# A change to a kernel

A Trainium2 kernel in Tile. Each change is traced through the code before it is run; then its result is given, and at the end why.

## The inputs

From the reference program:

~~~python
D_MODEL = 1024
BATCH = 1
SEQ = 512
DEPTH = 2
RW_HEADS = 8
RW_HEAD_DIM = 64
RW_WIDTH = RW_HEADS * RW_HEAD_DIM
RW_DECAY_LORA = 64
RW_ICLR_LORA = 64
RW_GATE_LORA = 128
RW_COLS = 3 * RW_WIDTH + RW_DECAY_LORA + RW_ICLR_LORA + RW_GATE_LORA
RW_GN_EPS = 64e-5
DA_HEADS = 4
DA_HEAD_DIM = 64
DA_WIDTH = DA_HEADS * 2 * DA_HEAD_DIM
DA_COLS = 3 * DA_WIDTH
DA_BLOCK = 128
GD_HEADS = 4
GD_HEAD_DIM = 128
GD_WIDTH = GD_HEADS * GD_HEAD_DIM
GD_CONV = 4
GD_CHUNK = 64
GD_COLS = 3 * GD_WIDTH + 2 * GD_HEADS + GD_WIDTH
N_BRANCH = 3
BRANCH_WIDTH = 512
GATE_COLS = N_BRANCH * D_MODEL
IN_COLS = RW_COLS + DA_COLS + GD_COLS + GATE_COLS
D_FF = 2816
ALPHA = (2.0 * DEPTH) ** 0.25
BETA = (8.0 * DEPTH) ** -0.25
kernel_name = "hybrid_rwkv7_diffattn_gdn_macaron_deepnorm"
F32 = jnp.float32
~~~

The reference program's inputs, by name, type and shape:

~~~text
x: float32 [1, 512, 1024]
ffn1_w_in: float32 [2, 1024, 5632]
ffn1_w_out: float32 [2, 2816, 1024]
ln1_g: float32 [2, 1024]
ln1_b: float32 [2, 1024]
mix_w_in: float32 [2, 1024, 8456]
rw_shift_mu: float32 [2, 1792]
rw_w0: float32 [2, 512]
rw_w_up: float32 [2, 64, 512]
rw_a0: float32 [2, 512]
rw_a_up: float32 [2, 64, 512]
rw_g_up: float32 [2, 128, 512]
rw_k_k: float32 [2, 512]
rw_k_a: float32 [2, 512]
rw_r_k: float32 [2, 8, 64]
rw_ln_g: float32 [2, 512]
rw_ln_b: float32 [2, 512]
da_lam_q1: float32 [2, 64]
da_lam_k1: float32 [2, 64]
da_lam_q2: float32 [2, 64]
da_lam_k2: float32 [2, 64]
da_norm_g: float32 [2, 128]
gd_conv_w: float32 [2, 4, 1536]
gd_a_log: float32 [2, 4]
gd_dt_bias: float32 [2, 4]
gd_norm_g: float32 [2, 128]
mix_w_branch: float32 [2, 3, 512, 1024]
mix_w_out: float32 [2, 1024, 1024]
ln2_g: float32 [2, 1024]
ln2_b: float32 [2, 1024]
ffn2_w_in: float32 [2, 1024, 5632]
ffn2_w_out: float32 [2, 2816, 1024]
ln3_g: float32 [2, 1024]
ln3_b: float32 [2, 1024]
~~~

## The kernel

This version passes the check below. Parts that the changes do not touch are left out, as marked.

~~~python
import math
from collections import deque
from contextlib import ExitStack
import concourse.bass as bass
import concourse.tile as tile
from concourse import mybir
from concourse._compat import with_exitstack
F32 = mybir.dt.float32
F32R = mybir.dt.float32r
I32 = mybir.dt.int32
ACTF = mybir.ActivationFunctionType
ALU = mybir.AluOpType
AX = mybir.AxisListType
D = 1024
T = 512
NT = T // 128
# ... lines 17 to 32 left out
for _c in "RDRDRRDGGDGG":
    _n = "RDG".index(_c)
    ORDER.append((_n, sum(n == _n for n, _ in ORDER)))
UNIT_COLS = [lambda h: [128 * c for c in (h, 4 + h, 8 + h)],
             lambda h: [DA0 + 128 * c for c in (h, 4 + h, 8 + h)],
             lambda h: [GD0 + 128 * c for c in (4 + h, h, 8 + h)] + [GD0 + 1544 + 128 * h]]
EWF = 3
AB = 1
# ... lines 41 to 47 stand in the diff
T2B = 53
WRB = 4
WPB = 3
class Queue:
    def __init__(self, eng, cost, est):
        self.eng, self.cost, self.est, self.t = eng, cost, est, 0.0
        self.last, self.inorder = None, False
    def __getattr__(self, op):
# ... lines 56 to 67 left out
class Estimate:
# ... lines 69 to 94 left out
    def c_act(self, op, n, k):
        return 80 + n / 1.2 + (94 if any(hasattr(k.get(x), "tensor") for x in ("scale", "bias")) else 0)
# ... lines 97 to 113 left out
class Net:
    def __init__(self, ctx, tc, a):
# ... lines 116 to 127 left out
        self.ps = pool("ps", 8 - PJB, space=bass.MemoryType.PSUM)
        self.consts()
    def t2(self, shape=(128, 512), dt=F32, name="t2"):
        return self.t2p.tile(list(shape), dt, tag="t2", name=name)
    def psum(self, shape=(128, 512), name="ps"):
        return self.ps.tile(list(shape), F32, tag="ps", name=name)
    def sm(self, n, name, bufs=None):
        return self.smp.tile([128, n], F32, tag=name, name=name, bufs=bufs)
    def m128(self, name):
        return self.smp.tile([128, 128], F32, tag="m", name=name, bufs=12)
    def mm(self, out, lhsT, rhs, **kw):
        return self.nc.tensor.matmul(out, lhsT, rhs, **kw)
    def tr(self, out, in_, ident):
        return self.nc.tensor.transpose(out, in_, ident)
    def consts(self):
        nc, c = self.nc, self.const
        P = 128
        self.ones = c.tile([P, P], F32, name="ones")
        nc.gpsimd.memset(self.ones, 1.0)
        self.ident = c.tile([P, P], F32, name="ident")
        nc.gpsimd.affine_select(out=self.ident, in_=self.ones, pattern=[[-1, P]], compare_op=ALU.is_equal,
# ... lines 149 to 151 left out
    def more_consts(self):
        nc, c = self.nc, self.const
        P = 128
        def tri(name, sign, base):
            m = c.tile([P, P], F32, name=name)
            nc.gpsimd.affine_select(out=m, in_=self.ones, pattern=[[-sign, P]], compare_op=ALU.is_ge,
                                    fill=0.0, base=base, channel_multiplier=sign)
            return m
        self.m_gt = tri("m_gt", 1, -1)
        self.m_le = tri("m_le", -1, 0)
        self.r_gt, self.r_le = (c.tile([P, P], F32R, name=n) for n in ("r_gt", "r_le"))
        nc.gpsimd.tensor_copy(out=self.r_gt, in_=self.m_gt)
        nc.gpsimd.tensor_copy(out=self.r_le, in_=self.m_le)
        self.r_id = c.tile([P, P], F32R, name="r_id")
        nc.gpsimd.tensor_copy(out=self.r_id, in_=self.ident)
        self.neg = c.tile([P, 2, 2, P], F32R, name="neg")
        for i, m in enumerate((self.m_gt, self.m_le)):
# ... lines 169 to 180 stand in the diff
            for j in range(3):
                nc.gpsimd.affine_select(out=self.m3[r, j, :], in_=self.ones[r, 0:64], pattern=[[1, 64]],
                                        compare_op=ALU.is_ge, fill=0.0, base=-1 if j == 0 else 0, channel_multiplier=-1)
        self.bd = c.tile([P, P], F32, name="bd")
        nc.gpsimd.memset(self.bd, 0.0)
        nc.gpsimd.memset(self.bd[0:64, 0:64], 1.0)
        nc.gpsimd.memset(self.bd[64:128, 64:128], 1.0)
        self.r_bd = c.tile([P, P], F32R, name="r_bd")
        nc.gpsimd.tensor_copy(out=self.r_bd, in_=self.bd)
        b, nb = 16, P // 32
        self.lev = c.tile([P, P], F32, name="lev")
        nc.gpsimd.memset(self.lev, 0.0)
        v = self.lev.rearrange("p (n h b) -> p n h b", h=2, b=b)[:, :, 0, :]
        nc.gpsimd.memset(v, 1.0)
        nc.gpsimd.affine_select(out=v, in_=v, pattern=[[-2 * b, nb], [0, b]], compare_op=ALU.is_ge,
# ... lines 196 to 210 stand in the diff
        nc.gpsimd.affine_select(out=self.ndist, in_=self.ndist, pattern=[[-1, 512]], compare_op=ALU.is_ge,
                                fill=-1e30, base=384, channel_multiplier=1)
        self.mhalf = c.tile([P, 16], F32, name="mhalf")
        nc.gpsimd.memset(self.mhalf, -0.5)
    def bc(self, m, n):
        return m[:, None, :].to_broadcast([128, n, m.shape[-1]])
    def rsqrt(self, out, in_, scale, eps, n):
        nc = self.nc
        nc.vector.tensor_scalar(out=out, in0=in_, scalar1=scale, scalar2=eps, op0=ALU.mult, op1=ALU.add)
# ... lines 220 to 232 left out
    def ahead(self, n, split=True):
        while self.plan and self.plan[0] is not None and len(self.ready) + len(self.raw) < n + LOADED:
            self.raw.append(self.load(*self.plan.popleft()))
        while split and self.raw and len(self.ready) < n:
            self.ready.append(self.parts(*self.raw.popleft()))
    def load(self, src, nk):
        raw = self.wrp.tile([128, 1024], F32, tag="wr", name="wr")[:, 0:nk * src.shape[1]]
        self.nc.sync.dma_start(out=raw.rearrange("p (k c) -> p k c", k=nk), in_=src.rearrange("(k p) c -> p k c", p=128))
        return raw, nk
    def parts(self, raw, nk, early=False):
        nc = self.nc
        n = raw.shape[-1]
        if n == 32 * KD:
            raw = raw.rearrange("p (k c) -> p k c", k=nk)[:, :, 0:8]
            w = self.wp.tile([128, 1024], F32R, tag="wh", name="wab")[:, 0:16 * KD].rearrange("p (k c) -> p k c", k=nk)
            nc.scalar.copy(out=w[:, :, 0:8], in_=raw)
            nc.vector.tensor_tensor(out=w[:, :, 8:16], in0=raw, in1=w[:, :, 0:8].bitcast(F32), op=ALU.subtract)
            return [w[:, k, :] for k in range(nk)]
        if early:
            hi, lo = ([self.t2(dt=F32R, name="we") for _ in range(2)] for _ in range(2))
# ... lines 253 to 255 left out
        for i, (h, l) in enumerate(zip(hi, lo)):
            nc.scalar.copy(out=h, in_=raw[:, m * i:m * i + m])
            nc.vector.tensor_tensor(out=l, in0=raw[:, m * i:m * i + m], in1=h.bitcast(F32), op=ALU.subtract)
        return [[t.rearrange("p (k c) -> p k c", c=n // nk)[:, k, :] for t in ts for k in range(nk // len(ts))]
                for ts in (hi, lo)]
    def plan_col(self, wd, c0):
        (self.plan if self.nearly >= EARLY else self.first).append((wd[:, c0:c0 + 128], 8))
        self.nearly += 1
    def plan_out(self, wd, k0, n):
        for half in range(2):
            for kp in range(0, n, 2):
                self.plan.append((wd[(k0 + kp) * 128:(k0 + kp + 2) * 128, 512 * half:512 * half + 512], 2))
    def plan_ffn(self, w_in, w_out):
        self.nearly = 0
        for g0, g1 in GROUPS:
# ... lines 271 to 275 left out
            else:
                self.plan.append(None)
    def plan_mix(self, wm, wb, wo):
        self.nearly = 0
        for c0 in [128 * 12, 128 * 13]:
            self.plan_col(wm, c0)
        for i, (n, h) in enumerate(ORDER):
            if i == AB:
                self.plan.append((wm[:, GD0 + 1536:GD0 + 1568], 8))
# ... lines 285 to 300 left out
        self.mm(out, lh[0], rh[0], start=first, stop=False)
        self.mm(out, lh[0], rh[1], start=False, stop=False)
        self.mm(out, lh[1], rh[0], start=False, stop=last)
    def split(self, src, name, n=512):
# ... lines 305 to 307 left out
        nc.scalar.copy(out=hi, in_=src)
# ... lines 309 to 311 left out
    def halves(self, src, out, scale=1.0):
# ... lines 313 to 340 left out
    def ln(self, xt, lnp, short):
        nc = self.nc
        st = self.sm(12, "lnst")
# ... lines 344 to 347 left out
        rs = self.sm(2, "lnrs")
# ... lines 349 to 389 left out
    def early_proj(self, half):
        s = slice(256 * half, 256 * half + 256)
        for i, wc in enumerate(self.ew):
            if half == 0:
                self.early.append(self.ps.tile([128, 512], F32, tag="pj", name="pe", bufs=PJB))
# ... lines 395 to 400 left out
        for tt in (2, 3):
# ... lines 402 to 423 left out
    def out_acc(self, lhs, scale, acc):
        n = len(lhs)
        for half in range(2):
            ps = [self.psum(name="oa") for _ in range(NT)]
# ... lines 428 to 442 left out
    def out_last(self, lhs, scale, acc, g, b, out=None):
# ... lines 444 to 452 left out
        for tt in range(NT):
# ... lines 454 to 470 left out
    def seven_lhs(self, t, odd):
        TT = self.nc.vector.tensor_tensor
# ... lines 473 to 477 left out
        TT(out=r1[:, a], in0=t[:, b], in1=odd[:, b], op=ALU.add)
        TT(out=r1[:, b], in0=r1[:, a], in1=t[:, a], op=ALU.subtract)
        x3 = self.split(r1, "sa")
        TT(out=r2[:, a], in0=t[:, a], in1=t[:, b], op=ALU.subtract)
        TT(out=r2[:, b], in0=odd[:, a], in1=r1[:, b], op=ALU.subtract)
# ... lines 483 to 490 left out
    def seven_rhs(self, B):
        TT = self.nc.vector.tensor_tensor
# ... lines 493 to 522 left out
        bank = lambda tag, n: [self.ps.tile([128, 512], F32, tag=tag, name="oa", bufs=n) for _ in range(2)]
# ... lines 524 to 553 left out
    def ffn(self, w_out, g, b, out=None):
        nc = self.nc
        acc = [[None, None] for _ in range(NT)]
        for g0, g1 in GROUPS:
            hs = []
            seven = g1 <= SEVEN
            for j in range(g0, g1):
# ... lines 561 to 579 left out
                if seven and j == g0:
                    B = [self.seven_load(w_out, g0)]
# ... lines 582 to 591 left out
    def load_x(self, x):
# ... lines 593 to 604 left out
        for tt in (2, 3):
            load(tt)
            raw.append(self.load(*self.first.popleft()))
        p = self.psum(name="warm")
        for _ in range(5):
            self.mm(p[:, 0:128], self.ident, self.ident, start=True, stop=True)
        for tt in range(2):
# ... lines 612 to 616 left out
    def params(self, l):
        nc, a = self.nc, self.a
        rows = self.m128("rows")
# ... lines 620 to 637 left out
        pt = self.prm.tile([128, 128], F32, tag="pt", name="pt")
        nc.vector.tensor_copy(out=pt, in_=p)
        P = {k: (lambda c0: (lambda j=0: pt[:, c0 + j:c0 + j + 1]))(c) for k, c in col.items()}
# ... lines 641 to 643 left out
        def derive(name, src, cnt, s1, s2):
            nonlocal n
            c = col[src]
            nc.vector.tensor_scalar(out=dv[:, n:n + cnt], in0=pt[:, c:c + cnt], scalar1=s1, scalar2=s2,
                                    op0=ALU.mult, op1=ALU.add)
            P[name] = (lambda c0: (lambda j=0: dv[:, c0 + j:c0 + j + 1]))(n)
# ... lines 650 to 658 left out
        self.P = P
# ... lines 660 to 666 left out
        nc.scalar.copy(out=self.gup[0], in_=gup)
        nc.vector.tensor_tensor(out=self.gup[1], in0=gup, in1=self.gup[0].bitcast(F32), op=ALU.subtract)
        lq = self.t2((128, 4, 64), name="lq")
        for j, nm in enumerate(("lam_q1", "lam_q2", "lam_k1", "lam_k2")):
            nc.sync.dma_start(out=lq[:, j, :], in_=a["da_" + nm][l][None, :].to_broadcast([128, 64]))
        nc.vector.tensor_tensor(out=lq[:, 0:2, :], in0=lq[:, 0:2, :], in1=lq[:, 2:4, :], op=ALU.mult)
        ls = self.prm.tile([128, 3], F32, tag="ls", name="ls")
        nc.vector.tensor_reduce(out=ls[:, 0:2], in_=lq[:, 0:2, :], axis=AX.X, op=ALU.add)
        nc.scalar.activation(out=ls[:, 0:2], in_=ls[:, 0:2], func=ACTF.Exp)
        nc.vector.tensor_scalar(out=ls[:, 2:3], in0=ls[:, 1:2], scalar1=self.lam_init, scalar2=None, op0=ALU.subtract)
        nc.vector.tensor_tensor(out=ls[:, 2:3], in0=ls[:, 2:3], in1=ls[:, 0:1], op=ALU.subtract)
        self.nlam = ls[:, 2:3]
        self.dtb = self.prm.tile([128, 4], F32, tag="dtb", name="dtb")
        self.nea = self.prm.tile([128, 4], F32, tag="nea", name="nea")
        nc.sync.dma_start(out=self.dtb, in_=a["gd_dt_bias"][l][None, :].to_broadcast([128, 4]))
# ... lines 682 to 767 stand in the diff
        nc = self.nc
        t = self.t2(name="sh")
        nc.scalar.activation(out=t, in_=p, func=ACTF.Identity, scale=self.P["omu"](j))
        nc.vector.scalar_tensor_tensor(out=t[:, 1:T], in0=p[:, 0:T - 1], scalar=self.P["mu"](j), in1=t[:, 1:T],
                                       op0=ALU.mult, op1=ALU.add)
        return t
    def rw_col(self, j):
        return self.shift((yield from self.proj()), j)
    def rw_lora(self):
        nc = self.nc
        t = yield from self.rw_col(12)
        nc.scalar.activation(out=t[0:64, :], in_=t[0:64, :], func=ACTF.Tanh)
        self.wdad = self.twice(t, "wdad")
        t = yield from self.rw_col(13)
        nc.scalar.activation(out=t, in_=t, func=ACTF.Tanh, scale=0.5)
        nc.vector.tensor_scalar(out=t, in0=t, scalar1=0.5, scalar2=0.5, op0=ALU.mult, op1=ALU.add)
        self.gd = self.split(t, "gd")
    def tok4(self, src, name):
        p = self.psum(name="tk")
        for tt in range(NT):
            self.tr(p[:, 128 * tt:128 * tt + 128], src[:, 128 * tt:128 * tt + 128], self.ident)
        t = self.t2((128, 4, 128), name=name)
        self.nc.scalar.copy(out=t.rearrange("p a b -> p (a b)"), in_=p)
        return t
    def rw_pair(self, j, r, k, v):
        nc, P, t2 = self.nc, self.P, self.t2
        TT = nc.vector.tensor_tensor
        STT = nc.vector.scalar_tensor_tensor
        cw = -math.exp(-0.5) / 2
        cs = slice(128 * j, 128 * j + 128)
# ... lines 798 to 800 left out
        quad = lambda name: [t2((128, 2, 2, 128), name=name) for _ in range(2)]
        pw = self.psum(name="pw")
        self.mm64(pw, self.lora, self.wdad, 0, cs, slice(0, T))
        lw = t2(name="lw")
        nc.scalar.activation(out=lw, in_=pw, func=ACTF.Tanh, scale=0.5, bias=P["hw0"](j))
        nc.vector.tensor_scalar(out=lw, in0=lw, scalar1=cw, scalar2=cw, op0=ALU.mult, op1=ALU.add)
        AR = quad("AR")
        for h in range(2):
            nc.scalar.activation(out=AR[h][:, :, 0, :], in_=hv(k, h), func=ACTF.Identity, scale=P["k_k"](j))
        p = self.psum((128, 4, 128), "pkk")
        for tt in range(NT):
            self.tr(p[:, tt, :], AR[tt // 2][:, tt % 2, 0, :], self.ident)
        sq = t2(name="sq")
        nc.scalar.activation(out=sq, in_=p.rearrange("p t c -> p (t c)"), func=ACTF.Square)
        G = t2(name="G")
        for c in range(8):
            s = slice(64 * c, 64 * c + 64)
            nc.vector.tensor_tensor_scan(out=G[:, s], data0=self.ones[:, 0:64], data1=lw[:, s],
                                         initial=0.0, op0=ALU.mult, op1=ALU.add)
        VU, KB = ([t2((128, 4, 128), name=n) for _ in range(2)] for n in ("VU", "KB"))
        p = self.psum((128, 4, 128), "pv2")
        for tt in range(NT):
            self.tr(p[:, tt, :], v[:, 128 * tt:128 * tt + 128], self.ident)
        for q in range(2):
            qs = slice(64 * q, 64 * q + 64)
            nc.scalar.copy(out=VU[q][qs], in_=p[qs])
        yield
        pa = self.psum(name="pa")
        self.mm64(pa, self.lora, self.wdad, 1, cs, slice(0, T))
        ta = t2(name="ta")
        nc.scalar.activation(out=ta, in_=pa, func=ACTF.Tanh, scale=0.5, bias=P["ha0"](j))
        E = lw
        nc.scalar.activation(out=E, in_=G, func=ACTF.Exp)
        nc.scalar.activation(out=G, in_=G, func=ACTF.Exp, scale=-1.0)
        Ef = self.sm(8, "Ef", bufs=4)
        nc.gpsimd.tensor_copy(out=Ef, in_=c8(E)[:, :, 63])
        n2 = self.sm(8, "n2", bufs=4)
        nn2 = self.sm(8, "nn2", bufs=4)
        nc.vector.tensor_reduce(out=n2, in_=c8(sq), axis=AX.X, op=ALU.add)
        nc.vector.tensor_scalar(out=n2, in0=n2, scalar1=1e-6, scalar2=None, op0=ALU.add)
        nc.vector.reciprocal(out=n2, in_=n2)
        nc.vector.tensor_scalar(out=nn2, in0=n2, scalar1=-1.0, scalar2=None, op0=ALU.mult)
        be = t2(name="be")
        for h in range(2):
            STT(out=hv(be, h), in0=hv(ta, h), scalar=1.0, in1=AR[h][:, :, 0, :], op0=ALU.add, op1=ALU.mult)
        STT(out=be, in0=be, scalar=0.5, in1=G, op0=ALU.mult, op1=ALU.mult)
        nc.scalar.activation(out=ta, in_=ta, func=ACTF.Identity, scale=P["hka"](j), bias=P["oka"](j))
        TT(out=k, in0=k, in1=ta, op=ALU.mult)
        STT(out=sq, in0=r, scalar=P["r_k"](j), in1=k, op0=ALU.mult, op1=ALU.mult)
        kap = k
        nc.gpsimd.tensor_tensor(out=kap, in0=k, in1=G, op=ALU.mult)
        for h in range(2):
            TT(out=c4(AR[h][:, :, 0, :])[:, :, :, 1:64], in0=c4(AR[h][:, :, 0, :])[:, :, :, 1:64],
               in1=c4(hv(E, h))[:, :, :, 0:63], op=ALU.mult)
            nc.gpsimd.tensor_tensor(out=AR[h][:, :, 1, :], in0=hv(r, h), in1=hv(E, h), op=ALU.mult)
        yield
        pb = self.psum(name="pb")
        for i, t in enumerate(self.split(sq, "sq")):
# ... lines 859 to 876 stand in the diff
        for tt in range(NT):
            self.tr(p[:, tt, :], kap[:, 128 * tt:128 * tt + 128], self.ident)
        for q in range(2):
            qs = slice(64 * q, 64 * q + 64)
            nc.scalar.copy(out=KB[q][qs], in_=p[qs])
        p = self.psum((128, 4, 128), "pb")
        for tt in range(1, NT):
            self.tr(p[:, tt, :], be[:, 128 * tt - 64:128 * tt + 64], self.ident)
# ... lines 885 to 891 stand in the diff
            for tp in range(2):
                for q in range(2):
                    c = slice(256 * h + 128 * tp + 64 * q, 256 * h + 128 * tp + 64 * q + 64)
                    qs = slice(64 * q, 64 * q + 64)
                    os = slice(64 - 64 * q, 128 - 64 * q)
                    for e in range(2):
                        rs = slice(64 * e, 64 * e + 64)
                        self.mm(ps[e][qs, tp, 0:2 + q:1 + q, :], kap[rs, c], AR[h][rs, tp, :, qs], start=True, stop=True)
                        self.mm(ps[e][os, tp, 1 + q, :], be[rs, c], AR[h][rs, tp, 1, qs], start=True, stop=True)
            for e in range(2):
                M = t2((128, 512), name="M")
                Sh.append(M[:, 384:512])
                M = M[:, 0:384].rearrange("p (t c i) -> p t c i", t=2, c=3)
                TT(out=M, in0=ps[e], in1=self.m3[:, None, :, :].to_broadcast([128, 2, 3, 64]), op=ALU.mult)
                Ms[e].append(M)
            yield
        nb = nn2[:, :, None].to_broadcast([128, 8, 64])
        R = [t2((128, 4, 2, 64), name="R") for _ in range(2)]
        R8 = [t.rearrange("p t e i -> p (t e) i") for t in R]
        p = self.psum((128, 4, 2, 64), "pMV")
        for tt in range(NT):
            for e in range(2):
                for q in range(2):
                    qs = slice(64 * q, 64 * q + 64)
                    self.mm(p[qs, tt, e, :], Ms[e][tt // 2][qs, tt % 2, 0, :], VU[q][qs, tt, 64 * e:64 * e + 64], start=True, stop=True)
        TT(out=R8[0], in0=p.rearrange("p t e i -> p (t e) i"), in1=nb, op=ALU.mult)
        yield
        p = self.psum((128, 4, 128), "paT")
# ... lines 920 to 938 stand in the diff
        S3 = t2((128, 3, 128), name="S")
        Sh += [S3[:, c, :] for c in range(3)]
        Ss = [None]
        for c in range(8):
            tt, q = c // 2, c % 2
            os = slice(64 - 64 * q, 128 - 64 * q)
            S = Ss[c]
            if c > 0:
                pU = self.psum((128, 128), "pU")
                self.mm(pU, W[:, tt, :], S, start=True, stop=True)
                TT(out=VU[q][os, tt, :], in0=pU[os, :], in1=U0[os, tt, :], op=ALU.add)
            else:
                nc.scalar.copy(out=VU[q][os, tt, :], in_=U0[os, tt, :])
            yield
            if c < 7:
                pS = self.psum((128, 128), "pS")
                self.mm(pS, KB[q][:, tt, :], VU[q][:, tt, :], start=True, stop=True)
                Sn = Sh[c]
                src = pS
                if c > 0:
                    src = Sn
                    TT(out=Sn, in0=pS, in1=S, op=ALU.add)
                STT(out=Sn, in0=src, scalar=Ef[:, c:c + 1], in1=self.bd, op0=ALU.mult, op1=ALU.mult)
                Ss.append(Sn)
# ... lines 963 to 965 left out
        for tt in range(NT):
            h, tp = tt // 2, tt % 2
            for q in range(2):
                qs = slice(64 * q, 64 * q + 64)
                S = Ss[2 * tt + q]
                for e in range(2):
                    self.mm(pY[qs, tt, 64 * e:64 * e + 64], Ms[e][h][:, tp, 1 + q, :], VU[q][:, tt, 64 * e:64 * e + 64],
                            start=e == 0, stop=S is None, skip_group_check=True)
                if S is not None:
                    self.mm(pY[qs, tt, :], AR[h][:, tp, 1, qs], S, start=False, stop=True, skip_group_check=True)
        nc.scalar.copy(out=Y, in_=pY)
        yield
        st = self.sm(16, "gn")
        Yg = Y.rearrange("p t (e i) -> p (t e) i", e=2)
        b64 = lambda t: t[:, :, None].to_broadcast([128, 8, 64])
        nc.vector.tensor_reduce(out=st[:, 0:8], in_=Yg, axis=AX.X, op=ALU.add)
        nc.vector.tensor_scalar(out=st[:, 0:8], in0=st[:, 0:8], scalar1=1.0 / 64, scalar2=None, op0=ALU.mult)
        TT(out=Yg, in0=Yg, in1=b64(st[:, 0:8]), op=ALU.subtract)
        sq = t2((128, 8, 64), name="ysq")
        nc.scalar.activation(out=sq, in_=Yg, func=ACTF.Square)
        yield
        nc.vector.tensor_reduce(out=st[:, 8:16], in_=sq, axis=AX.X, op=ALU.add)
        self.rsqrt(st[:, 8:16], st[:, 8:16], 1.0 / 64, GN_EPS, 8)
        yield
        TT(out=Yg, in0=Yg, in1=b64(st[:, 8:16]), op=ALU.mult)
        yield
        p = self.psum(name="pyT")
        for tt in range(NT):
# ... lines 994 to 997 left out
        nc.scalar.activation(out=y, in_=p, func=ACTF.Identity, scale=P["ln_g"](j), bias=P["ln_b"](j))
        TT(out=y, in0=y, in1=bv, op=ALU.add)
        TT(out=y, in0=y, in1=pg, op=ALU.mult)
        self.ys[0][j] = y
    def gdn_ab(self):
        nc = self.nc
        w = self.w()
        p = self.ps.tile([128, 512], F32, tag="pj", name="pab", bufs=PJB)
        for k in range(KD):
            self.mm(p[0:16, :], w[k], self.xTh[:, k, :], start=k == 0, stop=False)
            self.mm(p[0:16, :], w[k], self.xTl[:, k, :], start=False, stop=k == KD - 1)
# ... lines 1009 to 1011 left out
        nc.scalar.copy(out=ab, in_=p[0:16])
        self.active.append([3, self.gdn_scalars(ab), 0.0])
    def gdn_scalars(self, ab):
# ... lines 1015 to 1017 left out
        for tt in range(NT):
# ... lines 1019 to 1055 left out
        nc.scalar.activation(out=self.eG, in_=p3, func=ACTF.Exp)
    def gdn_conv(self, ct):
        nc, P, t2 = self.nc, self.P, self.t2
        STT = nc.vector.scalar_tensor_tensor
        p = yield from self.proj()
        c = t2(name="cv")
        nc.scalar.activation(out=c, in_=p, func=ACTF.Identity, scale=P["conv"](36 + ct))
        for s in (1, 2, 3):
            STT(out=c[:, s:T], in0=p[:, 0:T - s], scalar=P["conv"](12 * (3 - s) + ct), in1=c[:, s:T],
                op0=ALU.mult, op1=ALU.add)
        t = t2(name="ct")
        nc.scalar.activation(out=t, in_=c, func=ACTF.Tanh, scale=0.5)
        STT(out=t, in0=t, scalar=1.0, in1=c, op0=ALU.add, op1=ALU.mult)
        return t
    def gdn_z(self):
        p = yield from self.proj("pz")
        sz = self.t2(name="sz")
        self.nc.scalar.activation(out=sz, in_=p, func=ACTF.Tanh, scale=0.5)
        self.nc.vector.scalar_tensor_tensor(out=sz, in0=sz, scalar=1.0, in1=p, op0=ALU.add, op1=ALU.mult)
        return sz
    def gdn_head(self, h, k, q, v, sz):
        nc, P, t2 = self.nc, self.P, self.t2
        TT = nc.vector.tensor_tensor
        STT = nc.vector.scalar_tensor_tensor
# ... lines 1080 to 1082 left out
        for j in range(2):
            p = self.psum((128, 4, 128), "kqT")
            for tt in range(NT):
                self.tr(p[:, tt, :], KQ[j][:, 128 * tt:128 * tt + 128], self.ident)
            for tt in range(NT):
                nc.scalar.activation(out=self.m128("gsq"), in_=p[:, tt, :], func=ACTF.Square,
                                     accum_out=nrm[:, 4 * j + tt:4 * j + tt + 1])
            if j == 0:
                nc.scalar.copy(out=Kt, in_=p)
# ... lines 1092 to 1096 left out
        TT(out=bs, in0=nrm[:, 0:4], in1=self.beta[:, :, h], op=ALU.mult)
        TT(out=bn2, in0=bs, in1=nrm[:, 0:4], op=ALU.mult)
        TT(out=kws, in0=bn2, in1=eG[:, 0, :], op=ALU.mult)
# ... lines 1100 to 1102 left out
        L = t2((128, 4, 128), name="gL")
        iT = t2((128, 4, 128), name="giT")
        for tp in range(2):
            gr = [t2((128, 2, 2, 128), dt=F32R, name="gr") for _ in range(2)]
            for e in range(2):
                for q in range(2):
                    g1 = self.g2[e][:, 2 * tp + q, h:h + 1]
                    nc.vector.tensor_scalar(out=gr[e][:, 0, q, :], in0=self.m_gt, scalar1=g1, scalar2=None, op0=ALU.mult)
# ... lines 1111 to 1113 left out
            self.mm(pd, self.r_id, self.neg, start=True, stop=False, skip_group_check=True)
            for e in range(2):
                self.mm(pd[:, 0], self.r_le, gr[e][:, 0], start=False, stop=e == 1, skip_group_check=True)
            for e in range(2):
                self.mm(pd[:, 1], self.r_gt, gr[e][:, 1], start=False, stop=e == 1, skip_group_check=True)
            dc = t2((128, 2, 2, 128), name="dc")
            nc.scalar.activation(out=dc, in_=pd, func=ACTF.Exp)
            yield
            pk = self.psum((128, 2, 2, 128), "pk")
            for q in range(2):
                tt = 2 * tp + q
                s = slice(128 * tt, 128 * tt + 128)
                for j in range(2):
                    self.mm(pk[:, j, q, :], KQ[0][:, s], KQ[j][:, s], start=True, stop=True)
                STT(out=L[:, tt, :], in0=pk[:, 0, q, :], scalar=bn2[:, tt:tt + 1], in1=dc[:, 0, q, :],
# ... lines 1129 to 1135 stand in the diff
            s = slice(128 * tt, 128 * tt + 128)
            z = Z[:, s]
            rv = self.m128("rv")
            nc.vector.tensor_scalar(out=rv, in0=Vt[:, tt, :], scalar1=bs[:, tt:tt + 1], scalar2=0.5,
                                    op0=ALU.mult, op1=ALU.mult)
            if tt > 0:
                rk = self.m128("rk")
                nc.vector.tensor_scalar(out=rk, in0=Kt[:, tt, :], scalar1=kws[:, tt:tt + 1], scalar2=-1.0,
# ... lines 1144 to 1146 left out
                self.mm(pw, rk, z, start=True, stop=True)
                nw = self.m128("nw")
                nc.scalar.copy(out=nw, in_=pw)
            yield
            pv = self.psum((128, 128), "pv")
            self.mm(pv, z, rv, start=True, stop=tt == 0)
            if tt > 0:
                self.mm(pv, nw, S, start=False, stop=True)
            vn = self.m128("vn")
            nc.vector.tensor_copy(out=vn, in_=pv)
            if tt < NT - 1:
                kd = self.m128("kd")
# ... lines 1159 to 1161 left out
            if tt < NT - 1:
                pS = self.psum((128, 128), "pgS")
                self.mm(pS, kd, vn, start=True, stop=True)
                Sn = self.smp.tile([128, 128], F32, tag="S", name="gS", bufs=4)
                if tt > 0:
                    STT(out=Sn, in0=S, scalar=eG[:, 2, tt:tt + 1], in1=pS, op0=ALU.mult, op1=ALU.add)
# ... lines 1168 to 1172 left out
            self.mm(po[:, 0, :], iT[:, tt, :], vn, start=True, stop=True)
            if tt > 0:
                self.mm(po[:, 1, :], KQ[1][:, s], Sp, start=True, stop=True)
                nc.scalar.activation(out=o, in_=po[:, 1, :], func=ACTF.Identity, scale=eG[:, 0, tt:tt + 1])
                TT(out=o, in0=o, in1=po[:, 0, :], op=ALU.add)
            else:
                nc.scalar.copy(out=o, in_=po[:, 0, :])
            sq = self.m128("gosq")
            nc.scalar.activation(out=sq, in_=o, func=ACTF.Square, scale=nqs[:, tt:tt + 1], accum_out=ss[:, tt:tt + 1])
        self.rsqrt(ss, ss, 1.0 / 128, 1e-6, 4)
        TT(out=ss, in0=ss, in1=nqs, op=ALU.mult)
        p = yield from self.norm_T(O, ss)
        y = t2(name="y")
        STT(out=y, in0=p, scalar=P["hgng"](), in1=sz, op0=ALU.mult, op1=ALU.mult)
        self.ys[2][h] = y
    def norm_T(self, O, rs):
        nc = self.nc
        for tt in range(NT):
            nc.vector.tensor_scalar(out=O[:, tt, :], in0=O[:, tt, :], scalar1=rs[:, tt:tt + 1], scalar2=None, op0=ALU.mult)
        yield
        p = self.psum(name="pyT")
        for tt in range(NT):
            self.tr(p[:, 128 * tt:128 * tt + 128], O[:, tt, :], self.ident)
        return p
    def da_col(self, ct):
        p = yield from self.proj()
        if ct < 4:
            return self.halves(p, [self.t2(dt=F32R, name="dq") for _ in range(2)], 2.0 ** (2 * ct - 1))
# ... lines 1201 to 1203 left out
        self.nc.scalar.copy(out=t, in_=p)
        return t
    def da_head(self, h, q, k, v):
        nc, P, t2 = self.nc, self.P, self.t2
        STT = nc.vector.scalar_tensor_tensor
# ... lines 1209 to 1211 left out
        rs = self.sm(4, "drs")
# ... lines 1213 to 1299 left out
    def unit(self, n, h):
        while sum(it[0] < 3 for it in self.active) >= WIDTH:
            self.pump(True)
        cols = (h, 4 + h, 8 + h)
        if n == 0:
            mixer, cols = self.rw_pair, [self.rw_col(c) for c in cols]
        elif n == 1:
            mixer, cols = self.da_head, [self.da_col(c) for c in cols]
        else:
            mixer, cols = self.gdn_head, [self.gdn_conv(c) for c in (4 + h, h, 8 + h)] + [self.gdn_z()]
# ... lines 1310 to 1331 left out
        for _ in main:
# ... lines 1333 to 1374 left out
~~~

## The check

Each version is built for the chip and then run in the instruction-level simulator with its race detector on. The run must end, and the outputs must be finite and agree with the reference within bounds. A version can fail by a data race, a semaphore race, a deadlock, NaN or inf, wrong values, a read of memory that it has not written, or a refusal by the build. The simulator fills memory that was never written with NaN and refuses most reads of bytes that still belong to an earlier tile. Tile gives a tile its slot at its first write; tiles of one tag take their slots in the order in which the code first writes them, while other ready work may be reordered; a deadlock over slots is found when the kernel is built. The race detector takes semaphore waits and drains, with what follows from them, as order. Queue order serves between TensorE's matmuls and transposes, except in the row-tile case below; on another engine it does not order a compute instruction's write after an earlier compute instruction's read, whatever the distance. It also counts as data races, when nothing orders them, two engines on one PSUM bank and 32-partition quadrant, reads included; two matmuls from different row tiles of one tiling mode into one bank and quadrant; and two Pool instructions in which different Q7 cores both read or both write the same 16 partitions, the cores being counted from each operand's start partition. A wait on an engine's compute instruction covers its earlier compute instructions. Most reads of SBUF or PSUM bytes last written under another tensor's name are refused, padding included.

## Change 1, to the kernel above

~~~diff
--- before.py
+++ after.py
@@ -41,7 +41,6 @@
 LATE = 11
 AHEAD = 2
 LOADED = 1
-BLK = 8 * (16 * 128 + 16)
 WIDTH = 4
 CAP = 1300.0
 PJB = 3
@@ -169,12 +168,6 @@
             for j in range(2):
                 nc.gpsimd.tensor_scalar(out=self.neg[:, i, j, :], in0=m, scalar1=1e30, scalar2=-1e30, op0=ALU.mult,
                                         op1=ALU.add)
-        def pair(name, src, r0):
-            m = c.tile([P, P], F32, name=name)
-            nc.gpsimd.tensor_copy(out=m, in_=src)
-            nc.gpsimd.memset(m[r0:r0 + 64, 64 - r0:128 - r0], 0.0)
-            return m
-        self.b_gt = pair("b_gt", self.m_gt, 64)
         self.m3 = c.tile([P, 3, 64], F32, name="m3")
         for h in range(2):
             r = slice(64 * h, 64 * h + 64)
@@ -196,15 +189,17 @@
                                 fill=0.0, base=-b, channel_multiplier=1)
         nc.gpsimd.affine_select(out=v, in_=v, pattern=[[2 * b, nb], [0, b]], compare_op=ALU.is_ge,
                                 fill=0.0, base=2 * b - 1, channel_multiplier=-1)
+        self.lev64 = c.tile([P, 64], F32, name="lev64")
+        for q in range(2):
+            nc.gpsimd.tensor_copy(out=self.lev64[64 * q:64 * q + 64, :], in_=self.lev[64 * q:64 * q + 64, 64 * q:64 * q + 64])
         zt = self.t2(name="zt")
         nc.gpsimd.memset(zt, 0.0)
-        self.xd, self.nxd = [], 0
-        for _ in range(3):
-            t = self.tc.dram_tile([8 * BLK], F32, name="Xd")
-            nc.sync.dma_start(out=t[0:128 * 1024].rearrange("(p c) -> p c", p=128)[:, 0:512], in_=zt)
-            nc.sync.dma_start(out=t[0:128 * 1024].rearrange("(p c) -> p c", p=128)[:, 512:1024], in_=zt)
-            nc.sync.dma_start(out=t[128 * 1024:].rearrange("(p c) -> p c", p=128), in_=zt[:, 0:8])
-            self.xd.append(t)
+        self.xd, self.nxd = {False: [], True: []}, 0
+        for whole in (False, True, False, True):
+            t = self.tc.dram_tile([128 * 520], F32, name="Xd")
+            nc.sync.dma_start(out=t[0:128 * 512].rearrange("(p c) -> p c", p=128), in_=zt)
+            nc.sync.dma_start(out=t[128 * 512:].rearrange("(p c) -> p c", p=128), in_=zt[:, 0:8])
+            self.xd[whole].append(t)
         self.ndist = c.tile([P, 512], F32, name="ndist")
         nc.gpsimd.iota(self.ndist, pattern=[[1, 512]], base=-384, channel_multiplier=-1,
                        allow_small_or_imprecise_dtypes=True)
@@ -682,86 +677,98 @@
         nc.sync.dma_start(out=self.nea, in_=a["gd_a_log"][l][None, :].to_broadcast([128, 4]))
         nc.scalar.activation(out=self.nea, in_=self.nea, func=ACTF.Exp)
         nc.vector.tensor_scalar(out=self.nea, in0=self.nea, scalar1=-1.0, scalar2=None, op0=ALU.mult)
-    def inverse(self, Ls, whole):
-        nc = self.nc
-        n = len(Ls)
-        r4 = lambda t: t.rearrange("p (n i) -> p n i", n=4)
-        blk = lambda t, b: t[:, 128 * b:128 * b + 128]
-        Ld = self.tc.dram_tile([8 * BLK], F32, name="Ld")
-        Xd = self.xd[self.nxd % len(self.xd)]
+    def inverse(self, L, whole):
+        nc = self.nc
+        n, m = (4, 128) if whole else (8, 64)
+        nb = 8 * n
+        r = lambda t: t.rearrange("p (n i) -> p n i", n=n)
+        H = [slice(0, 64), slice(64, 128)]
+        cols = lambda q: H[q] if whole else H[0]
+        st = 16 * m + 16
+        Ld = self.tc.dram_tile([128 * 520], F32, name="Ld")
+        xd = self.xd[whole]
+        Xd = xd[self.nxd % len(xd)]
         self.nxd += 1
-        full = lambda t, e: bass.AP(t.tensor, t.offset + 4 * e * BLK, [[128, 128], [BLK, 4], [1, 128]])
-        diag = lambda t: bass.AP(t.tensor, t.offset, [[BLK // 8, 32 * n], [128, 16], [1, 16]])
+        if whole:
+            full = lambda t, d: [(bass.AP(t.tensor, t.offset, [[m, 128], [8 * st, n], [1, m]]), r(d))]
+        else:
+            full = lambda t, d: [(bass.AP(t.tensor, t.offset + q * 4 * n * st, [[m, 64], [4 * st, n], [1, m]]), r(d)[H[q]])
+                                 for q in range(2)]
+        diag = lambda t: bass.AP(t.tensor, t.offset, [[st, nb], [m, 16], [1, 16]])
         B = self.t2((128, 2, 16, 16), name="LX")
-        Lb, Xb = B[0:32 * n, 0], B[0:32 * n, 1]
-        Tb = self.m128("Tb")[0:32 * n]
+        Lb, Xb = B[0:nb, 0], B[0:nb, 1]
+        Tb = self.m128("Tb")[0:nb]
         nc.gpsimd.memset(Xb, 1.0)
         nc.gpsimd.affine_select(out=Xb, in_=Xb, pattern=[[1, 16], [-1, 16]], compare_op=ALU.is_equal,
                                 fill=0.0, base=0, channel_multiplier=0)
-        for e in range(n):
-            nc.sync.dma_start(out=full(Ld, e), in_=r4(Ls[e]))
+        for d, t in full(Ld, L):
+            nc.sync.dma_start(out=d, in_=t)
         nc.sync.dma_start(out=Lb, in_=diag(Ld))
         yield
-        mLs = []
         for i in range(15):
             if i % 4 == 3:
                 yield
             if i == 7:
-                for L in Ls:
-                    mLs.append(self.t2(name="imL"))
-                    nc.gpsimd.tensor_tensor(out=r4(mLs[-1]), in0=r4(L), in1=self.bc(self.lev, 4), op=ALU.mult)
-            m = 15 - i
-            t = Tb[:, 0:m * (i + 1)].rearrange("p (a b) -> p a b", a=m)
-            nc.vector.tensor_tensor(out=t, in0=Lb[:, i + 1:16, i:i + 1].to_broadcast([32 * n, m, i + 1]),
-                                    in1=Xb[:, i:i + 1, 0:i + 1].to_broadcast([32 * n, m, i + 1]), op=ALU.mult)
+                mL = self.t2((128, n, 64), name="imL")
+                for q in range(2) if whole else range(1):
+                    s = H[q] if whole else slice(0, 128)
+                    nc.gpsimd.tensor_tensor(out=mL[s], in0=r(L)[s, :, cols(q)],
+                                            in1=self.lev64[s, None, :].to_broadcast([64 if whole else 128, n, 64]), op=ALU.mult)
+            k = 15 - i
+            t = Tb[:, 0:k * (i + 1)].rearrange("p (a b) -> p a b", a=k)
+            nc.vector.tensor_tensor(out=t, in0=Lb[:, i + 1:16, i:i + 1].to_broadcast([nb, k, i + 1]),
+                                    in1=Xb[:, i:i + 1, 0:i + 1].to_broadcast([nb, k, i + 1]), op=ALU.mult)
             nc.vector.tensor_tensor(out=Xb[:, i + 1:16, 0:i + 1], in0=Xb[:, i + 1:16, 0:i + 1], in1=t, op=ALU.subtract)
         nc.sync.dma_start(out=diag(Xd), in_=Xb)
         yield
-        X = [self.t2(name="iX") for _ in Ls]
-        for e in range(n):
-            nc.sync.dma_start(out=r4(X[e]), in_=full(Xd, e))
-        yield
-        Z = [self.t2(name="iZ") for _ in Ls]
-        for e in range(n):
-            nc.vector.transpose(out=Z[e], in_=X[e])
-        for e in range(n):
-            mL = mLs[e]
-            p = self.psum(name="ip")
-            for b in range(4):
-                self.mm(blk(p, b), blk(mL, b), blk(Z[e], b), start=True, stop=True)
-            nc.scalar.copy(out=mL, in_=p)
+        X = self.t2(name="iX")
+        for d, t in full(Xd, X):
+            nc.sync.dma_start(out=t, in_=d)
+        yield
+        Z = self.t2(name="iZ")
+        L4, X4, Z4 = r(L), r(X), r(Z)
+        nc.vector.transpose(out=Z, in_=X)
+        p = self.psum((128, n, 64), name="ip")
+        for b in range(n):
+            for q in range(2):
+                self.mm(p[H[q], b, :], mL[H[q], b, :], Z4[H[q], b, cols(q)], start=True, stop=True)
+        nc.scalar.copy(out=mL, in_=p)
+        yield
+        p = self.psum((128, n, 64), name="ip")
+        for b in range(n):
+            for q in range(2):
+                self.mm(p[H[q], b, :], X4[H[q], b, cols(q)], mL[H[q], b, :], start=True, stop=True)
+        for q in range(2) if whole else range(1):
+            s = H[q] if whole else slice(0, 128)
+            nc.vector.tensor_tensor(out=Z4[s, :, cols(q)], in0=Z4[s, :, cols(q)], in1=p[s], op=ALU.subtract)
+        nc.vector.transpose(out=X, in_=Z)
+        yield
+        for w, at in ((32, (0, 64)),) + (((64, (0,)),) if whole else ()):
+            c0 = lambda a: a if whole else 0
+            pt = self.t2((128, n, w), name="ipt")
+            p = self.psum((128, n, w), name="ip")
+            for b in range(n):
+                for a in at:
+                    c = c0(a)
+                    self.mm(p[a:a + w, b, :], L4[a + w:a + 2 * w, b, c:c + w], Z4[a + w:a + 2 * w, b, c + w:c + 2 * w],
+                            start=True, stop=True)
+            for a in at:
+                nc.scalar.copy(out=pt[a:a + w], in_=p[a:a + w])
             yield
-            pz = self.psum(name="ip")
-            for b in range(4):
-                self.mm(blk(pz, b), blk(X[e], b), blk(mL, b), start=True, stop=True)
-            nc.vector.tensor_tensor(out=Z[e], in0=Z[e], in1=pz, op=ALU.subtract)
-            nc.vector.transpose(out=X[e], in_=Z[e])
-            yield
-        for w, at in ((32, (0, 64)),) + (((64, (0,)),) if whole else ()):
-            pts = []
-            for e in range(n):
-                L4, Z4 = r4(Ls[e]), r4(Z[e])
-                pts.append(self.t2((128, 4, w), name="ipt"))
+            p = self.psum((128, n, w), name="ip")
+            for b in range(n):
                 for a in at:
-                    p = self.psum((128, 4, w), name="ip")
-                    for b in range(4):
-                        self.mm(p[a:a + w, b, :], L4[a + w:a + 2 * w, b, a:a + w], Z4[a + w:a + 2 * w, b, a + w:a + 2 * w],
-                                start=True, stop=True)
-                    nc.scalar.copy(out=pts[e][a:a + w], in_=p[a:a + w])
-            yield
-            for e in range(n):
-                X4, Z4, pt = r4(X[e]), r4(Z[e]), pts[e]
-                for a in at:
-                    p = self.psum((128, 4, w), name="ip")
-                    for b in range(4):
-                        self.mm(p[a:a + w, b, :], X4[a:a + w, b, a:a + w], pt[a:a + w, b, :], start=True, stop=True)
-                    nc.vector.tensor_scalar(out=Z4[a:a + w, :, a + w:a + 2 * w], in0=p[a:a + w], scalar1=-1.0,
-                                            scalar2=None, op0=ALU.mult)
-                if whole and w == 32:
-                    p = self.psum((128, 4, w), name="ip")
-                    for b in range(4):
-                        self.mm(p[w:2 * w, b, :], pt[0:w, b, :], X4[0:w, b, 0:w], start=True, stop=True)
-                    nc.scalar.activation(out=X4[w:2 * w, :, 0:w], in_=p[w:2 * w], func=ACTF.Copy, scale=-1.0)
+                    c = c0(a)
+                    self.mm(p[a:a + w, b, :], X4[a:a + w, b, c:c + w], pt[a:a + w, b, :], start=True, stop=True)
+            for a in at:
+                c = c0(a)
+                nc.vector.tensor_scalar(out=Z4[a:a + w, :, c + w:c + 2 * w], in0=p[a:a + w], scalar1=-1.0,
+                                        scalar2=None, op0=ALU.mult)
+            if whole and w == 32:
+                p = self.psum((128, n, w), name="ip")
+                for b in range(n):
+                    self.mm(p[w:2 * w, b, :], pt[0:w, b, :], X4[0:w, b, 0:w], start=True, stop=True)
+                nc.scalar.activation(out=X4[w:2 * w, :, 0:w], in_=p[w:2 * w], func=ACTF.Copy, scale=-1.0)
             yield
         return Z
     def shift(self, p, j):
@@ -859,18 +866,18 @@
             self.mm(pb, self.r_bd, t, start=i == 0, stop=i == 1)
         bv = v
         TT(out=bv, in0=v, in1=pb, op=ALU.mult)
-        Ls = [t2((128, 4, 128), name="L") for _ in range(2)]
-        ps = [self.psum((128, 4, 128), "pL") for _ in range(2)]
-        for tt in range(NT):
-            for e in range(2):
-                rs = slice(64 * e, 64 * e + 64)
-                self.mm(ps[e][:, tt, :], AR[tt // 2][rs, tt % 2, 0, :], be[rs, 128 * tt:128 * tt + 128], start=True, stop=True)
+        Lc = t2((128, 2, 4, 64), name="L")
+        p = self.psum((128, 2, 4, 64), "pL")
         for e in range(2):
+            rs = slice(64 * e, 64 * e + 64)
             for tt in range(NT):
-                STT(out=Ls[e][:, tt, :], in0=ps[e][:, tt, :], scalar=n2[:, 2 * tt + e:2 * tt + e + 1], in1=self.b_gt,
-                    op0=ALU.mult, op1=ALU.mult)
-        yield
-        inv = self.inverse([L.rearrange("p a b -> p (a b)") for L in Ls], False)
+                for q in range(2):
+                    qs = slice(64 * q, 64 * q + 64)
+                    self.mm(p[qs, e, tt, :], AR[tt // 2][rs, tt % 2, 0, qs], be[rs, 128 * tt + 64 * q:128 * tt + 64 * q + 64],
+                            start=True, stop=True)
+        TT(out=Lc, in0=p, in1=n2.rearrange("p (t e) -> p e t", e=2)[:, :, :, None].to_broadcast([128, 2, 4, 64]), op=ALU.mult)
+        yield
+        inv = self.inverse(Lc.rearrange("p e t i -> p (e t i)"), False)
         next(inv)
         yield
         p = self.psum((128, 4, 128), "pk")
@@ -885,7 +892,7 @@
         self.mm(p[64:128, 0, :], be[:, 0:64], self.ident, start=True, stop=True)
         nc.scalar.copy(out=KB[0][64:128], in_=p[64:128])
         nc.scalar.copy(out=KB[1][0:64, 0:3], in_=p[0:64, 1:4])
-        Z = yield from inv
+        Z = (yield from inv).rearrange("p (e t i) -> p e t i", e=2, t=4)
         Ms, Sh = [[], []], []
         for h in range(2):
             ps = [self.psum((128, 2, 3, 64), "pM") for _ in range(2)]
@@ -920,19 +927,20 @@
         for tt in range(NT):
             self.tr(p[:, tt, :], AR[tt // 2][:, tt % 2, 0, :], self.ident)
         TT(out=R8[1], in0=p.rearrange("p t (e i) -> p (t e) i", e=2), in1=nb, op=ALU.mult)
+        U0, W = (t.rearrange("p t e i -> p t (e i)") for t in R)
         p = self.psum((128, 4, 128), "pW")
         for tt in range(NT):
-            for e in range(2):
-                self.mm(p[64 * e:64 * e + 64, tt, :], R[1][:, tt, e, :], Z[e][:, 128 * tt:128 * tt + 128], start=True, stop=True)
-        U0, W = (t.rearrange("p t e i -> p t (e i)") for t in R)
-        for q in range(2):
-            nc.scalar.copy(out=W[:, :, 64 - 64 * q:128 - 64 * q], in_=p[:, :, 64 * q:64 * q + 64])
+            for q in range(2):
+                qs, os = slice(64 * q, 64 * q + 64), slice(64 - 64 * q, 128 - 64 * q)
+                for e in range(2):
+                    self.mm(p[64 * e:64 * e + 64, tt, os], R[1][qs, tt, e, :], Z[qs, e, tt, :], start=True, stop=True)
+        nc.scalar.copy(out=W, in_=p)
         p = self.psum((128, 4, 128), "pU0")
         for tt in range(NT):
             for e in range(2):
                 for q in range(2):
-                    c = 2 * tt + q
-                    self.mm(p[64 - 64 * q:128 - 64 * q, tt, 64 * e:64 * e + 64], Z[e][:, 64 * c:64 * c + 64], R[0][:, tt, e, :],
+                    qs = slice(64 * q, 64 * q + 64)
+                    self.mm(p[64 - 64 * q:128 - 64 * q, tt, 64 * e:64 * e + 64], Z[qs, e, tt, :], R[0][qs, tt, e, :],
                             start=True, stop=True)
         nc.scalar.copy(out=U0, in_=p)
         yield
@@ -1129,7 +1137,7 @@
                     op0=ALU.mult, op1=ALU.mult)
             TT(out=iT[:, 2 * tp:2 * tp + 2, :], in0=pk[:, 1], in1=dc[:, 1], op=ALU.mult)
         yield
-        Z, = yield from self.inverse([L.rearrange("p a b -> p (a b)")], True)
+        Z = yield from self.inverse(L.rearrange("p a b -> p (a b)"), True)
         S = None
         O = t2((128, 4, 128), name="gO")
         for tt in range(NT):
~~~

### Trace

1. The hunks in order.
- `BLK` and the mask `b_gt` are removed.
- New constant `lev64` [128,64], copied on GpSimd from the diagonal halves of `lev`.
- `xd` becomes two lists of two zeroed DRAM tiles of 128*520 elements.
- `inverse` takes one `L`; n,m = (4,128) or (8,64); new DRAM patterns; 64-row matmuls; in the levels one PSUM tile per product, shared by the values of `a`.
- `rw_pair`: `Lc` [128,2,4,64], one PSUM tile `pL` for both `e` in place of two; the mask is dropped.
- `Z` is viewed as [p,e,t,i].
- `pW` and `pU0` matmuls now contract over `qs` (64 rows).
- `gdn_head` calls the new signature.

2. `lev64`. For q=0, out and in both start at partition 0; for q=1 both start at 64. Cores counted from each operand's start agree between the operands. The two copies write partitions 0-63 and 64-127 and read disjoint halves of `lev`. The earlier `affine_select` on `v` wrote partitions 64-127 with cores 4-7, and the q=1 copy reads them counted as cores 0-3; that is a read after write on one tile, which Tile tracks with a wait. All 128×64 elements are written before `i == 7`.

3. DRAM bounds. The tile holds 66560 elements.
- whole: st = 16*128+16 = 2064, nb = 32. `full` ends at 127*128 + 3*16512 + 127 = 65919. `diag` ends at 31*2064 + 15*128 + 15 = 65919.
- not whole: st = 1040, nb = 64. For q=1 the base is 32*1040 = 33280, the end 33280 + 63*64 + 7*4160 + 63 = 66495. `diag` ends at 63*1040 + 960 + 15 = 66495.
Both are inside. Block j of a matrix begins at j*(16m+16), row 16j and column 16j, so `diag` reads only bytes that `full(Ld)` wrote. Rows of 4096 elements per matrix fit the step of 4160. The two zeroing DMAs cover 65536 + 1024 = 66560 elements of each `Xd`, and separate lists keep the off-diagonal zeros from being overwritten by the other layout.

4. Does the dropped `b_gt` mask let unmasked values in? The recursion reads `Lb[:, i + 1:16, i:i + 1]`, strictly lower. `mL` is multiplied by `lev64`. The level w=32 reads `L4[a + w:a + 2 * w, b, c:c + w]`, a lower block. No diagonal or upper entry of `L` enters the result, so the values hold.

5. The new `pL` tile. `p = self.psum((128, 2, 4, 64), "pL")` is 512 fp32 per partition, 2 KiB, one bank. The Trainium skill, page "TensorE: Matmul & The Clock Gate", states that the row of the tile position comes from the start partition of the operands and the column from the start partition of the output. Operands are `AR[...][rs, ...]` and `be[rs, ...]` with `rs = slice(64 * e, 64 * e + 64)`; the output is `p[qs, e, tt, :]`.
- e=0, tt=0, q=0: row tile 0, out partitions 0-63, columns 0-63.
- e=0, tt=0, q=1: row tile 0, out partitions 64-127, columns 0-63.
- e=0, tt=3, q=0 and q=1: row tile 0, columns 192-255.
- e=1, tt=0, q=0: row tile 64, out partitions 0-63, columns 256-319.
- e=1, tt=3, q=1: row tile 64, out partitions 64-127, columns 448-511.
All sixteen are 64×64 tiles, one tiling mode.

6. Is anything ordering e=1 after e=0? Both write quadrants 0-3 of the same bank from different row tiles. No instruction stands between e=0, tt=3, q=1 and e=1, tt=0, q=0; the only reader, `TT(out=Lc, in0=p, ...)`, comes after both loops. Tile gives two TensorE instructions queue order only, and the check does not accept queue order across row tiles. All inputs of e=1 (`AR`, `be`) are written before e=0 starts, so no wait of an e=1 matmul follows from the completion of an e=0 matmul. The removed code had `ps = [... for _ in range(2)]` with `ps[e]`, a bank per row tile; that separation went with it. The Trainium skill, page "PSUM — Partial Sum Buffer", states that different row tiles cannot access one bank at once, that software has to synchronise them, and that such writes into one bank and quadrant raise a collision. This is a race of the kind the check lists, present on every schedule.

7. The matmuls in `inverse`. `self.mm(p[H[q], b, :], mL[H[q], b, :], Z4[H[q], b, cols(q)], ...)`: q=0 is row tile 0 into quadrants 0-1, q=1 row tile 64 into quadrants 2-3. The bank is shared, the quadrants are not. At w=32, first product: a=0 reads rows 32-63 into quadrant 0, a=64 reads rows 96-127 into quadrant 2; second product: row 0 into quadrant 0, row 64 into quadrant 2. Each quadrant has one row tile. `p` holds at most 8*64 = 512 columns. `pt[a:a + w]` is read only where it was copied. `X` and `Z` are written whole (both H halves for not whole). These places close.

8. `pW`. Output `p[64 * e:64 * e + 64, tt, os]`, operands `R[1][qs, ...]` and `Z[qs, ...]`.
- tt=0, q=0, e=0: row tile 0, quadrants 0-1, columns 64-127.
- tt=0, q=1, e=0: row tile 64, quadrants 0-1, columns 0-63.
One [128,4,128] tile is one bank, so two row tiles meet in the same bank and quadrants two instructions apart, with no wait. The old form contracted over all 128 rows. This is a second race of the same kind. The values would agree with the old swapped copies, since `os` carries the swap.

9. `pU0`. q=0 is row tile 0 into partitions 64-127, q=1 row tile 64 into partitions 0-63, for every e and tt. The quadrants stay disjoint by row tile, and the whole tile is written before `nc.scalar.copy(out=U0, in_=p)`.

10. Build and slots. Every matmul has both operands on the same start partition, one of 0, 32, 64, 96, with outputs in fp32 PSUM. `TT(out=Lc, ...)` has one PSUM input. The GpSimd `mL` product has SBUF operands that share a start partition. Use of tags `t2` and `ps` falls (one `L`, `iX`, `iZ`, `imL` instead of two; one `pL` bank), and `lev64` is half the size of the removed `b_gt`. The scheduling wrapper `Queue` and the pump are left out and are not judged.

11. Weighing. No printed line gives the build a clear reason to refuse, and the indices and values hold. `ORDER` begins with "R", so the first `rw_pair` runs early; it reaches `pL` before its own call of `inverse` and well before `pW`. The `pL` conflict of step 6 is certain on every schedule and should be reported first, with `pW` behind it. The version is expected to fail by a data race on a PSUM bank between row tiles.

Verdict before the run: it fails with a data race (chance of passing: 4 in 100).

### Result

The version failed with a data race.

~~~text
PsumBankConflict: PSUM bank conflict (core 0): PE WRITE(pL_3623) and the earlier PE WRITE(pL_3623) both use PSUM bank 4, partitions 0-31, and nothing orders them: the earlier instruction is PE instruction #1981 and engine PE is only synchronized with PE instructions through #1950. PSUM collision: two Tensor Engine matmuls from different row tiles (stationary operands at SBUF partitions 0 and 64, tiling mode 64x64) write the same PSUM bank quadrant (partitions 0-63 and 0-63) without ordering. The PE array runs different row tiles of one tiling mode concurrently; on trn2 this is NRT error 1004 (PSUM_COLLISION) at 4 or more fp32 columns per matmul and silently wrong sums at 1-2 columns.
Prior Instruction I-3630 :  PE Matmult out=[dt.float32@pL_3623_set+192:[[512, 64], [1, 64]]] in=[dt.float32@be_3522_set+384:[[512, 64], [1, 64]], dt.float32@AR_3426_set+256:[[512, 64], [1, 64]]] start_tensor_calc=True stop_tensor_calc=True tile_size=(64, 64) tile_position=(0, 0)  update:S[PE_49]+=11
Current Instruction I-3632 :  PE Matmult out=[dt.float32@pL_3623_set+256:[[512, 64], [1, 64]]] in=[dt.float32@be_3522_set+32768:[[512, 64], [1, 64]], dt.float32@AR_3425_set+32768:[[512, 64], [1, 64]]] start_tensor_calc=True stop_tensor_calc=True tile_size=(64, 64) tile_position=(64, 0) 
~~~

## Trying a fix

Step 6 found this fault: prior I-3630, ending `pL_3623_set+192`, position (0, 0), is e=0, tt=3; current I-3632, `pL_3623_set+256`, position (64, 0), is e=1, tt=0; both write partitions 0-63 of bank 4. `pW` (step 8) repeats the slip. Each row tile needs its own bank.

~~~diff
--- before.py
+++ after.py
@@ -868,5 +868,5 @@
         TT(out=bv, in0=v, in1=pb, op=ALU.mult)
         Lc = t2((128, 2, 4, 64), name="L")
-        p = self.psum((128, 2, 4, 64), "pL")
+        ps = [self.psum((128, 4, 64), "pL") for _ in range(2)]
         for e in range(2):
             rs = slice(64 * e, 64 * e + 64)
@@ -874,7 +874,9 @@
                 for q in range(2):
                     qs = slice(64 * q, 64 * q + 64)
-                    self.mm(p[qs, e, tt, :], AR[tt // 2][rs, tt % 2, 0, qs], be[rs, 128 * tt + 64 * q:128 * tt + 64 * q + 64],
+                    self.mm(ps[e][qs, tt, :], AR[tt // 2][rs, tt % 2, 0, qs], be[rs, 128 * tt + 64 * q:128 * tt + 64 * q + 64],
                             start=True, stop=True)
-        TT(out=Lc, in0=p, in1=n2.rearrange("p (t e) -> p e t", e=2)[:, :, :, None].to_broadcast([128, 2, 4, 64]), op=ALU.mult)
+        nt = n2.rearrange("p (t e) -> p e t", e=2)
+        for e in range(2):
+            TT(out=Lc[:, e], in0=ps[e], in1=nt[:, e, :, None].to_broadcast([128, 4, 64]), op=ALU.mult)
         yield
         inv = self.inverse(Lc.rearrange("p e t i -> p (e t i)"), False)
@@ -929,11 +931,12 @@
         TT(out=R8[1], in0=p.rearrange("p t (e i) -> p (t e) i", e=2), in1=nb, op=ALU.mult)
         U0, W = (t.rearrange("p t e i -> p t (e i)") for t in R)
-        p = self.psum((128, 4, 128), "pW")
+        ps = [self.psum((128, 4, 64), "pW") for _ in range(2)]
         for tt in range(NT):
             for q in range(2):
-                qs, os = slice(64 * q, 64 * q + 64), slice(64 - 64 * q, 128 - 64 * q)
+                qs = slice(64 * q, 64 * q + 64)
                 for e in range(2):
-                    self.mm(p[64 * e:64 * e + 64, tt, os], R[1][qs, tt, e, :], Z[qs, e, tt, :], start=True, stop=True)
-        nc.scalar.copy(out=W, in_=p)
+                    self.mm(ps[q][64 * e:64 * e + 64, tt, :], R[1][qs, tt, e, :], Z[qs, e, tt, :], start=True, stop=True)
+        for q in range(2):
+            nc.scalar.copy(out=W[:, :, 64 - 64 * q:128 - 64 * q], in_=ps[q])
         p = self.psum((128, 4, 128), "pU0")
         for tt in range(NT):
~~~

`pL` gets a bank per `e` and `pW` a bank per `q`, so no bank holds two row tiles; the `W` copies keep the column swap. Each pair needs two of the five `ps` slots and is consumed before the next yield, as `pM` already is. The main risk is a fault hidden until now, such as the GpSimd `mL` product starting at partition 64, whose Q7 cores differ from those of whole-tile Pool instructions. Chance of passing: 77 in 100.

The patched version passed the check.

The run confirms that with a bank per row tile, for `pL` by `e` and for `pW` by `q`, the version builds and passes; it was not run on a chip. The patch cures the fault and needs no wait between the matmuls. It gives up the single `pL` bank, the single `Lc` product and the single `W` copy. The `pW` hunk was not tested alone. The feared Pool fault did not show. That each row tile needs its own bank asks more than the rule: in `inverse` and `pU0` two row tiles still share a bank, in disjoint quadrants, and the patched version passed.

## Why change 1 failed

The rule that decides the case stands in the message and in the Trainium skill, page "PSUM — Partial Sum Buffer": different row tiles of one tiling mode must not write one bank and quadrant unsynchronised. Before the change `ps[e]` gave each row tile of `pL` its own bank, and `pW` contracted over all 128 rows. A chip would meet the fault as well: that page reports error 1004 from 4 fp32 columns per matmul, and these write 64.

The trace in hindsight. Step 6 decided it, with the row tiles listed in step 5. The first run settles that the build accepted the kernel, which step 10 left resting on the left-out `Queue` and pump, and that `pL` is met first. The `pW` conflict of step 8 was not reached; the patched version does not have it, and whether it would fail alone was not run. Steps 2, 3, 4, 7 and 9 concern code that the patched version keeps, and it passed in the simulator. Step 11 took the order of units from `ORDER`, whose driver is partly left out.

To carry over. When a change merges PSUM tiles or narrows a matmul's contraction to 64 rows or fewer, list for every matmul into a tile the operands' start partition and the output's quadrants; two row tiles of one tiling mode on one bank and quadrant with no wait between them collide even at disjoint columns.
